# A change to a kernel

A Trainium2 kernel in raw Bass. Each change is traced through the code before it is run; then its result is given, and at the end why.

## The inputs

From the reference program:

~~~python
D_MODEL = 1024
BATCH = 1
SEQ = 256
DEPTH = 1
SSD_WIDTH = D_MODEL
ATTN_WIDTH = D_MODEL
MIX_WIDTH = SSD_WIDTH + ATTN_WIDTH
SSD_HEAD_DIM = 64
SSD_HEADS = SSD_WIDTH // SSD_HEAD_DIM
SSD_GROUPS = 2
SSD_HEADS_PER_GROUP = SSD_HEADS // SSD_GROUPS
SSD_STATE = 128
SSD_CONV = 4
SSD_CHUNK = 128
SSD_CONV_DIM = SSD_WIDTH + 2 * SSD_GROUPS * SSD_STATE
ATTN_HEAD_DIM = 64
ATTN_HEADS = ATTN_WIDTH // ATTN_HEAD_DIM
KV_HEADS = 4
Q_PER_KV = ATTN_HEADS // KV_HEADS
KV_WIDTH = KV_HEADS * ATTN_HEAD_DIM
CMP_BLOCK = 32
CMP_STRIDE = 16
CMP_HIDDEN = 256
SLC_BLOCK = 64
SLC_TOPK = 16
WINDOW = 512
Q_BLOCK = 64
ROPE_THETA = 10000.0
N_GATES = 3
PEER_HEADS = 8
PEER_KEYS = 128
PEER_EXPERTS = PEER_KEYS * PEER_KEYS
PEER_KEY_DIM = 256
PEER_TOPK = 16
PEER_TOKEN_BLOCK = 128
DN_ALPHA = (2 * DEPTH) ** 0.25
DN_BETA = (8 * DEPTH) ** -0.25
LN_EPS = 1e-5
RMS_EPS = 1e-5
NEG_INF = -1e30
BIG = 1e30
IN_PROJ_DIM = sum(SPLIT_SIZES)
kernel_name = "hymba_ssd_nsa_peer_deepnorm"
~~~

The reference program's inputs, by name, type and shape:

~~~text
x: float32 [1, 256, 1024]
w_in: float32 [1, 1024, 5184]
conv_w: float32 [1, 4, 1536]
conv_b: float32 [1, 1536]
dt_bias: float32 [1, 16]
a_log: float32 [1, 16]
d_skip: float32 [1, 16]
ssd_norm_w: float32 [1, 1024]
cmp_pos_k: float32 [1, 32, 64]
cmp_w1_k: float32 [1, 2048, 256]
cmp_w2_k: float32 [1, 256, 64]
cmp_pos_v: float32 [1, 32, 64]
cmp_w1_v: float32 [1, 2048, 256]
cmp_w2_v: float32 [1, 256, 64]
attn_norm_w: float32 [1, 1024]
w_out: float32 [1, 2048, 1024]
ln1_g: float32 [1, 1024]
ln1_b: float32 [1, 1024]
peer_w_query: float32 [1, 1024, 2048]
peer_sub_keys: float32 [1, 8, 2, 128, 128]
peer_u: float32 [1, 16384, 1024]
peer_v: float32 [1, 16384, 1024]
ln2_g: float32 [1, 1024]
ln2_b: float32 [1, 1024]
~~~

## The kernel

This version passes the check below. Parts that the changes do not touch are left out, as marked.

~~~python
import itertools
import math
from contextlib import ExitStack
import numpy as np
import concourse.bass as bass
from concourse import mybir
P = 128
D = 1024
T = 256
NT = T // P
KD = D // P
NH = 16
# ... lines 13 to 17 left out
NCONV = CONV_C // P
# ... lines 19 to 24 left out
PH = 8
NKEY = 128
TOPK = 16
NEXP = NKEY * NKEY
# ... lines 29 to 31 left out
BELOW = -3e38
# ... lines 33 to 35 left out
TM_W = sum(n for _, n in TM_PIECES)
TM_Q = Q0 - DT0
TM_KV = KC0 - DT0
TM_G = TM_KV + G0 - KS0
C_ID, C_TRI, C_STRICT, C_MASK = 0, 128, 256, 384
C_ROPE = 512
C_CROPE = C_ROPE + NT * 4 * HD
C_CBIAS = C_CROPE + 2 * HD
C_CVALID = C_CBIAS + NT * NCMP
C_IOTA = C_CVALID + NT * NCMP
C_HEAD = C_IOTA + TOPK
C_ALL = C_HEAD + GQ
WSLOTS = 2
WPIECE = 4096
RING0 = 8
# ... lines 51 to 56 stand in the diff
PT_BANK = 2
Y_BANK = [4, 6]
DIAGS = 4
CHOOSE_STEPS = [2, 2, 2, 2, 2, 1, 2, 1, 1, 1, 2, 1, 1, 1, 1]
NU = [NH // 2, NH]
QUERIES = [[(0, 0, 1), (0, 1, 1), (1, 0, 2), (2, 0, 1), (2, 1, 1), (3, 0, 1), (3, 1, 1)], [(n, 0, 2) for n in range(4)]]
EARLY = 3
def step_tables():
    at = {eng: [[] for _ in range(NT * STEPS)] for eng in ("pe", "dve", "act")}
    def put(eng, k, what, *n):
        at[eng][k].append((what, *n))
    for u in range(1, NT * PH):
        for part in range(len(CHOOSE_STEPS)):
            put("dve", choice_step(u, part), "choose", u, part)
# ... lines 71 to 101 left out
    put("dve", 70, "taken")
# ... lines 103 to 106 left out
    for half in range(2):
# ... lines 108 to 128 left out
def choice_step(u, part):
    if u == 1:
        return part // 2
    if u == PH:
        return TOPK * u - 21 + max(part - 2, 0)
    return TOPK * u - 23 + part
def constants():
# ... lines 136 to 158 left out
    c[:, C_IOTA:C_IOTA + TOPK] = np.arange(TOPK)[None, :]
    c[:, C_HEAD:C_HEAD + GQ] = (np.arange(P)[:, None] // SLOT) == np.arange(GQ)[None, :]
    return c
def bank_plan():
    jobs, turn = {}, [0] * 8
    def add(bank, *name):
# ... lines 165 to 167 left out
    def rotate(*name):
        nonlocal k
        add(k % 6, *name)
# ... lines 171 to 176 left out
        for half in range(2):
# ... lines 178 to 207 left out
    def in_turn(banks, *names):
        for n, name in enumerate(names):
            add(banks[n % len(banks)], *name)
    def scores(i, u):
        add(S_BANKS[i][u % len(S_BANKS[i])], "S", i, u)
    def transposed(i, u):
        add(PT_BANK, "PT", i, u)
# ... lines 215 to 226 left out
    for n in range(2):
        add(Y_BANK[0] + n, "y", 0, n)
    turns = itertools.count()
    for items in step_tables()["pe"]:
        for what, *n in items:
            if what == "compressed":
                add(2, "sc", 1)
            elif what == "pcT":
                add(3, "pcT", 1)
# ... lines 236 to 248 left out
            elif what in ("q", "qpT", "s"):
                add(next(turns) % 4 if n[0] else 3, what, n[0], n[1])
    for n in range(2):
        add(Y_BANK[1] + n, "y", 1, n)
    return jobs
def layer(nc, x, xT, wts, conv, prm, normw, posT, w2, ln, skT, uv, const, out):
    fp = mybir.dt.float32
    u32 = mybir.dt.uint32
# ... lines 257 to 261 left out
    with ctx:
        def sb(name, shape, dt=fp):
            return ctx.enter_context(nc.sbuf_tensor(name, shape, dt))
        def sem(name):
            return ctx.enter_context(nc.semaphore(name))
        cst = sb("cst", [P, C_ALL])
        wring = sb("wring", [P, WSLOTS * WPIECE])
        ring2 = sb("ring2", [P, 2 * 2 * D])
        ring3 = sb("ring3", [P, 2 * 2 * D])
        late = sb("late", [P, NCONV * T + 4 * NT * D - 2 * D + NT * TM_W])
        x_sb = sb("x_sb", [P, NT, D])
        h_sb = x_sb
        B_tm = sb("B_tm", [P, NG, P])
        sk = sb("sk", [P, 2 * PH, NKEY])
        s_all = sb("s_all", [P, NT * PH * 2 * NKEY])
        lnw = sb("lnw", [P, 2, D])
        cw = sb("cw", [P, NCONV, TAPS + 1])
        pr = sb("pr", [P, 3, NH])
        nw = sb("nw", [P, 2 * KD])
        pos = sb("pos", [P, 2, CLEN // 2])
        w2s = sb("w2s", [P, 2, 2, HD])
        sg = sb("sg", [P, NT, 3 * NH])
        kcT = sb("kcT", [P, NKV, NCMP])
        kT = sb("kT", [P, 2, NKV, T])
        CBm = sb("CBm", [P, NG, P])
        dtb = sb("dtb", [P, 8, NT, NH])
        a_sb = sb("a_sb", [P, NT, NH])
        ea = sb("ea", [P, NT, 2, NH])
        st = sb("st", [P, 64])
        bn = sb("bn", [P, 2, 6])
        bna = sb("bna", [P, 2])
        nmx = sb("nmx", [P, 2 * NH])
        lsum = sb("lsum", [P, 2 * NH])
        coef = sb("coef", [P, 2 * NH])
        cst1 = sb("cst1", [P, 4, NH])
        ident_h = sb("ident_h", [P, P], mybir.dt.bfloat16)
        cmask_h = sb("cmask_h", [P, 4, P], mybir.dt.bfloat16)
        tmp = sb("tmp", [P, 7664])
        def view(at, *shape, src=None, parts=P):
            size = math.prod(shape)
            v = (tmp if src is None else src)[0:parts, at:at + size]
            if len(shape) == 1:
                return v
            names = "abcd"[:len(shape)]
            kw = {n: s for n, s in zip(names[1:], shape[1:])}
            return v.rearrange(f"p ({' '.join(names)}) -> p {' '.join(names)}", **kw)
        xc = view(0, NCONV, T, src=late)
        at_x = NCONV * T
        x_tm = view(at_x, NT, D, src=late)
        zs = view(at_x + NT * D, NT, D, src=late)
        S0 = view(at_x + 2 * NT * D, D, src=late)
        Vbd = view(at_x + (2 * NT + 1) * D, NKV, GQ, HD, src=late)
        tm = view(at_x + (2 * NT + 2) * D, NT, TM_W, src=late)
# ... lines 315 to 317 left out
        flat = s_all
# ... lines 319 to 326 left out
        xdt = view(4096, D)
        xdd = view(5120, D)
        w1v = [home.rearrange("p a n -> p (a n)").rearrange("p (c n) -> p c n", n=CHID) for home in (x_sb[:, :, :], sk[:, :, :])]
        ymixes = [s_all[:, i * 2 * D:(i + 1) * 2 * D] for i in range(NT)]
        qrs = [view(i * D, NH, HD, src=ring2) for i in range(NT)]
        qt = view(NT * D, NH, HD, src=ring2)
        squares = view((NT + 1) * D, D, src=ring2)
# ... lines 334 to 336 left out
        q_pair = view(2 * D, NH // 2, P, src=ring3)
        kc_pair = view(3 * D, NKV, 2, NCMP, src=ring3)
# ... lines 339 to 345 left out
        mixTs = [[view(512 * n, 4, P, src=late) for n in range(4)],
# ... lines 347 to 350 left out
        r1s = [view(at_x + 2 * NT * D, D, src=late), view(4096, D)]
        junks = [view(at_x, D, src=late), view(5120, D)]
        at_tm = at_x + (2 * NT + 2) * D
        q_place = [at_tm + i * TM_W + TM_Q for i in range(NT)]
        kv_place = [at_tm + i * TM_W + TM_KV for i in range(NT)]
        hot = view(q_place[0], 2 * TOPK * TOPK, src=late)
        diag = view(q_place[0] + 512, DIAGS, HD, src=late)
        halves = view(q_place[0] + 768, HD, src=late)
        alphas = view(q_place[0] + 832, HD, src=late)
        ks2 = view(q_place[1] + 256, 2, NKEY, src=late)
        cand = view(q_place[1] + 512, TOPK * TOPK, src=late)
        cand2 = view(q_place[1] + 768, TOPK * TOPK, src=late)
        top = view(kv_place[0] + 0, 2, TOPK, src=late)
        topif = view(kv_place[0] + 32, 2, TOPK, src=late)
        gtop = view(kv_place[0] + 64, TOPK, src=late)
        pij = view(kv_place[0] + 80, 2, TOPK, src=late)
        eij = view(kv_place[0] + 112, 2, TOPK, src=late)
# ... lines 368 to 373 stand in the diff
        wact = view(kv_place[1] + 32, 2, 2, TOPK, src=late)
        acc2 = view(4096, D)
        outb = [view(5120, D), view(6144, D)]
# ... lines 377 to 383 stand in the diff
        cmask = cst[:, C_MASK:C_MASK + P]
        full = [sem(f"bank{b}_full") for b in range(8)]
        free = [sem(f"bank{b}_free") for b in range(8)]
        w_here = [sem(f"w_here{s}") for s in range(WSLOTS)]
        first_here = [sem(f"first_here{c}") for c in range(5)]
        c_here = sem("c_here")
        x_here = sem("x_here")
        xT_here = [sem(f"xT_here{h}") for h in range(4)]
        prm_here = sem("prm_here")
        sk_here = sem("sk_here")
        ln_here = sem("ln_here")
        dve_step = sem("dve_step")
        act_step = sem("act_step")
# ... lines 397 to 424 left out
        mask_ready = sem("mask_ready")
        nm_ready = sem("nm_ready")
        p_ready = sem("p_ready")
        pv_done = sem("pv_done")
        o_taken = sem("o_taken")
        kcr_ready = sem("kcr_ready")
        pc_zero = sem("pc_zero")
        pairs_zero = sem("pairs_zero")
        k_upper = sem("k_upper")
        choose_step = sem("choose_step")
        yssd_ready = sem("yssd_ready")
        h_ready = sem("h_ready")
        gs_ready = sem("gs_ready")
# ... lines 438 to 443 stand in the diff
        gw_step = sem("gw_step")
        gate_ready = sem("gate_ready")
        diag_ready = sem("diag_ready")
        halves_ready = sem("halves_ready")
        crossed = sem("crossed")
        out_ready = sem("out_ready")
        out_done = sem("out_done")
        def row(slot):
            home, n = ((late, slot), (ring2, slot - 4), (ring3, slot - 6), (wring, slot - 8))[(slot >= 4) + (slot >= 6) + (slot >= 8)]
            return home[:, n * 2 * D:(n + 1) * 2 * D]
        slots = [g % RING0 if g < SWITCH else (g - SWITCH + RING0) % RING for g in range(NT * STEPS)]
        def arrivals(g):
            return slots[:g + 1].count(slots[g])
        def last_use(g):
            return max((k for k in range(g) if slots[k] == slots[g]), default=None)
        def group_of(u):
            groups = QUERIES[u // PH]
            return next(g for g, (piece, first, heads) in enumerate(groups) if 2 * piece + first <= u % PH < 2 * piece + first + heads)
        def await_full(eng, *name):
            b, n = J[name]
            eng.wait_ge(full[b], n + 1)
            return ps[:, b, :]
# ... lines 466 to 473 left out
        def taken(ins, *name):
            ins.then_inc(free[J[name][0]], 1)
# ... lines 476 to 482 left out
        def add_position(eng, w):
            half = CSTRIDE // 2
            for kv in range(NKV):
                for m in range(2):
                    pairs = kd[:, w, kv, m * CSTRIDE:(m + NCMP) * CSTRIDE].rearrange("p (n c j) -> p j c n", c=half, j=2)[:, 0, :, :]
                    rows = slice(m * half, (m + 1) * half)
                    last = eng.tensor_tensor(Xc[:, w, rows, kv * NCMP:(kv + 1) * NCMP], pairs, bc(pos[:, w, rows], 2, NCMP), ALU.add)
            return last
        shapes = [("blocks", 4, KD, P)] * 4 + [("rows", KD, w) for _, w in TM_PIECES] + [("rows", KD, 512)] * 2
        shapes += [("rows", CLEN // 2, CHID)] * 2 + [("rows", 4, D)] * 4 + [("rows", KD, 512)] * 4
# ... lines 493 to 515 left out
        def _(sp):
            for k in range(len(pieces)):
# ... lines 518 to 524 left out
                if k == 4:
                    for half in range(2):
                        at = starts[13] + half * NT * D
                        sp.dma_start(w1v[half].rearrange("p c n -> p (c n)"), wts[:, at:at + NT * D]).then_inc(w1v_here, 16)
                if k == 15:
                    await_full(sp, "hid", 1)
                    sp.dma_start(x_sb[:, :, :], x.rearrange("(i p) n -> p i n", p=P)).then_inc(x_here, 16)
                    sp.dma_start(sk[:, :, :], skT).then_inc(sk_here, 16)
                    for j in range(2):
                        sp.dma_start(lnw[:, j, :], ln[j:j + 1, :].to_broadcast([P, D])).then_inc(ln_here, 16)
                if k == len(pieces) - 2:
                    sp.wait_ge(h_ready, 2 * NT)
                    for j in range(2):
                        sp.dma_start(lnw[:, j, :], ln[2 + j:3 + j, :].to_broadcast([P, D])).then_inc(ln_here, 16)
                if k >= WSLOTS:
# ... lines 540 to 542 left out
                    else:
                        await_full(sp, *end)
# ... lines 545 to 559 left out
            for i in range(NT):
                for half in range(2):
                    cols = slice(half * 512, (half + 1) * 512)
# ... lines 563 to 566 left out
        def _(pe):
# ... lines 568 to 616 left out
            def chunk_scores(i):
                cols = slice(i * P, (i + 1) * P)
# ... lines 619 to 626 left out
            def chunk_sums(i):
                cols = slice(i * P, (i + 1) * P)
# ... lines 629 to 745 left out
            def key_scores(i, n):
# ... lines 747 to 750 left out
                for c in range(2 * heads):
                    last = mm(o[:, c * NKEY:(c + 1) * NKEY], qpTs[i][n][:, c, :], sk[:, 4 * piece + 2 * first + c, :], start=True, stop=True)
# ... lines 753 to 891 left out
                query_part(0, n, 0, 1)
                query_transposes(0, n)
                key_scores(0, n)
            def quadrants(o, factor, values, start, stop):
                for t in range(2):
                    tokens = slice(t * HD, (t + 1) * HD)
                    for n in range(2):
                        last = mm(o[t][n * HD:(n + 1) * HD, :], factor[tokens, :], values[tokens, n * 512:(n + 1) * 512],
                                  start=start, stop=stop, skip_group_check=True)
                return last
            def weighted(g, o):
                if g == 0:
                    pe.wait_ge(halves_ready, 4)
# ... lines 905 to 910 stand in the diff
                    pe.wait_ge(o_taken, 2 * NT)
                o = [await_free(pe, "y", i, n) for n in range(2)]
                for g in range(STEPS * i, STEPS * (i + 1)):
                    weighted(g, o)
                    for what, *n in items_at["pe"][g]:
                        if what == "compressed":
                            tokens_here(1)
                            compressed_scores(1)
                        elif what == "pcT":
                            compressed_transposes(1)
                        elif what == "scores":
                            scores(1, *n)
                        elif what == "PT":
# ... lines 924 to 939 left out
        def _(act):
# ... lines 941 to 943 left out
            def link(ins):
                steps[0] += 1
                ins.then_inc(act_step, 1)
                act.wait_ge(act_step, steps[0])
            act.wait_ge(pads_zero, 1)
            for c in range(NCONV):
                o = await_full(act, "xbc", c)
                taken(f(xbcT[:, c, TAPS - 1:], o[:, 0:T], ACT.Copy), "xbc", c)
            for c in range(4):
                o = await_full(act, "cmp", c)
                w, kv = c // 2, 2 * (c % 2)
                for e in range(2):
                    rows = slice(e * HD, (e + 1) * HD)
                    f(kd[0:HD, w, kv + e, :], o[rows, 0:T], ACT.Copy)
                    last = f(kd[HD:P, w, kv + e, 0:T - 1], o[rows, 1:T], ACT.Copy)
                taken(last, "cmp", c)
# ... lines 960 to 962 left out
            for i in range(NT):
                for half in range(2):
                    o = await_full(act, "xT", i, half)
                    taken(f(x_tm[:, i, half * 512:(half + 1) * 512], o, ACT.Copy), "xT", i, half)
            o = await_full(act, "BT")
            taken(f(B_tm[:, :, :], o[:, 0:NG * P].rearrange("p (g n) -> p g n", g=NG), ACT.Copy), "BT")
            def token_rows(n):
                at = sum(width for _, width in TM_PIECES[:n])
                width = TM_PIECES[n][1]
                for i in range(NT):
                    o = await_full(act, "tm", n, i)
                    taken(f(tm[:, i, at:at + width], o[:, 0:width], ACT.Copy), "tm", n, i)
            def gate_rows(n):
                for i in range(NT):
                    o = await_full(act, "z", n, i)
                    taken(f(zs[:, i, n * 512:(n + 1) * 512], o, ACT.Silu), "z", n, i)
            def decays(i):
                for n in range(4):
                    o = await_full(act, "seg", i, n)
                    taken(f(E[:, 4 * n:4 * n + 4, :], o.rearrange("p (h l) -> p h l", h=4), ACT.Exp), "seg", i, n)
            token_rows(0)
            act.wait_ge(dt_in, 1)
            link(f(dtb[:, 2, :, :], dtb[:, 1, :, :], ACT.Exp))
# ... lines 986 to 988 left out
            o = await_full(act, "acs")
            taken(f(ea[:, :, :, :], o[:, 0:NT * 2 * NH].rearrange("p (i n h) -> p i n h", i=NT, n=2), ACT.Exp), "acs")
            decays(0)
            token_rows(2)
            for g in range(NG):
                o = await_full(act, "st", g)
                taken(f(S0[:, g * 512:(g + 1) * 512], o, ACT.Copy), "st", g)
# ... lines 996 to 1015 left out
            def query_pairs(i, pieces):
                for n in pieces:
                    o = await_full(act, "qT", i, n)
                    if i == 0:
                        taken(f(q_pair[:, 4 * n:4 * n + 4, :], o.rearrange("p (h t) -> p h t", h=4), ACT.Copy), "qT", i, n)
                    else:
                        taken(f(qT[HD:P, 4 * n:4 * n + 4, :], o[0:HD, :].rearrange("p (h t) -> p h t", h=4), ACT.Copy), "qT", i, n)
            def keys(i):
                for b in range(2):
                    o = await_full(act, "kT", i, b)
                    k_b = o[0:HD, :].rearrange("p (h t) -> p h t", h=NKV)
                    if i == 0:
                        f(k_pair[0:HD, :, 0, b, :], k_b, ACT.Copy)
                        taken(f(k_pair[HD:P, :, 1, b, :], k_b, ACT.Copy), "kT", i, b)
                    else:
                        taken(f(kT[HD:P, b, :, P:T], k_b, ACT.Copy), "kT", i, b)
# ... lines 1032 to 1034 left out
            def compressed_copy(i):
                o = await_full(act, "pcT", i)
                taken(f(PcT, o.rearrange("p (h t) -> p h t", h=NKV), ACT.Copy), "pcT", i)
            def exps(i, u):
# ... lines 1039 to 1041 left out
                o = await_full(act, "S", i, u)
                if u > AHEAD:
                    await_full(act, "PT", i, u - AHEAD - 1)
# ... lines 1045 to 1048 left out
                taken(last, "S", i, u)
            def weight_copy(i, u):
                o = await_full(act, "PT", i, u)
                if i * NU[0] + u >= 2:
                    act.wait_ge(pv_done, i * NU[0] + u - 1)
                taken(f(PTs[:, u % 2, :, :], o.rearrange("p (x t) -> p x t", x=4), ACT.Copy), "PT", i, u)
            def attention_squares(i):
                act.wait_ge(o_taken, 2 * (i + 1))
                rms_sum(ymixes[i][:, D:2 * D], 1, D, 12, squares if i < NT - 1 else xdd)
            def hidden_copy(i):
                for n in range(2):
                    o = await_full(act, "hT", i, n)
                    taken(f(hTails[i][:, 4 * n:4 * n + 4, :], o.rearrange("p (h t) -> p h t", h=4), ACT.Copy), "hT", i, n)
            def query_copy(i, n):
                o = await_full(act, "q", i, n)
                width = 256 * QUERIES[i][n][2]
                taken(f(qtoks[i][n][:, 0:width], o[:, 0:width], ACT.Copy), "q", i, n)
            def query_transposed_copy(i, n):
                o = await_full(act, "qpT", i, n)
                blocks = 2 * QUERIES[i][n][2]
                taken(f(qpTs[i][n][:, 0:blocks, :], o[:, 0:blocks * P].rearrange("p (h t) -> p h t", h=blocks), ACT.Copy), "qpT", i, n)
            def cross(i, part):
                if part == 0:
                    act.wait_ge(row_used, STEPS * (i + 1))
                there = slice((1 - part) * HD, (2 - part) * HD)
                f(acc2[there, part * 512:(part + 1) * 512], ps[part * HD:(part + 1) * HD, Y_BANK[i] + 1 - part, :], ACT.Copy).then_inc(crossed, 1)
            def key_scores_copy(i, n):
                piece, first, heads = QUERIES[i][n]
                o = await_full(act, "s", i, n)
                place_of = (i * PH + 2 * piece + first) * 2 * NKEY
                taken(f(s_all[:, place_of:place_of + heads * 256], o[:, 0:heads * 256], ACT.Copy), "s", i, n)
# ... lines 1080 to 1086 left out
            for w in range(2):
                o = await_full(act, "hid", w)
                taken(f(hg[:, w, :], o[w * HD:w * HD + NKV * NCMP, 0:CHID], ACT.Gelu), "hid", w)
            for w in range(2):
                o = await_full(act, "hidT", w)
                taken(f(hTs[:, w, :, :], o[:, 0:2 * NKV * NCMP].rearrange("p (c n) -> p c n", c=2), ACT.Copy), "hidT", w)
            exps(0, 0)
            o = await_full(act, "kcT")
            for e in range(2):
                f(kc_pair[e * HD:(e + 1) * HD, :, e, :], o[0:HD, 0:NKV * NCMP].rearrange("p (k n) -> p k n", k=NKV), ACT.Copy)
            taken(f(kcT[HD:P, :, :], o[0:HD, 0:NKV * NCMP].rearrange("p (k n) -> p k n", k=NKV), ACT.Copy), "kcT")
            exps(0, 1)
            exps(0, 2)
            compressed_exp(0)
            compressed_copy(0)
            for u in range(NU[0]):
                weight_copy(0, u)
                if u + AHEAD < NU[0]:
                    exps(0, u + AHEAD)
            attention_squares(0)
            root(12, 1, 2)
            query_pairs(1, range(2))
            root(24, 1, 3)
            query_pairs(1, range(2, 4))
            keys(1)
            hidden_copy(0)
# ... lines 1113 to 1119 stand in the diff
            for t in range(2):
                same = slice(t * HD, (t + 1) * HD)
                f(halves[same, :], ident[same, same], ACT.Copy).then_inc(halves_ready, 1)
                f(alphas[same, :], ident[same, same], ACT.Copy, scale=ALPHA).then_inc(halves_ready, 1)
            act.wait_ge(halves_ready, 4)
            for g in range(NT * STEPS):
                u, k = g // TOPK, g % TOPK
                e = u % 2
                act.wait_ge(dot_done, g + 1)
                f(wact[:, e, 0, k:k + 1], hdot[:, e, k:k + 1], ACT.Gelu).then_inc(w_step, 1)
                if k == 0:
                    act.wait_ge(gate_ready, u + 1)
                act.wait_ge(w_step, g + 1)
                f(wact[:, e, 1, k:k + 1], wact[:, e, 0, k:k + 1], ACT.Copy, scale=gate[:, e, k:k + 1]).then_inc(gw_step, 1)
# ... lines 1134 to 1137 left out
                for what, *n in items_at["act"][g]:
# ... lines 1139 to 1160 left out
                    elif what == "s":
                        key_scores_copy(*n)
# ... lines 1163 to 1166 left out
        def _(dve):
            V = nc.vector
            steps = [0]
            def link(ins):
                steps[0] += 1
                ins.then_inc(dve_step, 1)
                dve.wait_ge(dve_step, steps[0])
# ... lines 1174 to 1176 left out
            for c in range(NCONV):
                await_taken(dve, "xbc", c)
                link(V.tensor_scalar(xc[:, c, :], xbcT[:, c, 0:T], cw[:, c, 0:1], cw[:, c, TAPS:TAPS + 1], ALU.mult, ALU.add))
                for k in range(1, TAPS):
                    ins = V.scalar_tensor_tensor(xc[:, c, :], xbcT[:, c, k:k + T], cw[:, c, k:k + 1], xc[:, c, :], ALU.mult, ALU.add)
                    if k < TAPS - 1:
                        link(ins)
# ... lines 1184 to 1190 left out
            link(tt(dtb[:, 0, :, :], tm[:, :, 0:NH], bc(pr[:, 0, :], 1, NT), ALU.add))
# ... lines 1192 to 1194 left out
            def rope(i):
                for n in range(3):
                    await_taken(dve, "tm", n, i)
                q = heads(tm[:, i, TM_Q:TM_Q + D])
# ... lines 1199 to 1204 left out
                link(tt(qrs[i], q, bc(qc, 1, NH), ALU.mult))
                tt(qrs[i], qrs[i], qt, ALU.add).then_inc(qr_ready, 1)
            dve.wait_ge(c_here, 16)
            dve.wait_ge(dt_ln, 1)
            link(V.tensor_scalar(dtb[:, 4, :, :], dtb[:, 2, :, :], 1.0, None, ALU.add))
            link(V.tensor_scalar(dtb[:, 5, :, :], dtb[:, 4, :, :], -1.0, None, ALU.add))
            link(tt(dtb[:, 5, :, :], dtb[:, 2, :, :], dtb[:, 5, :, :], ALU.subtract))
            link(V.reciprocal(dtb[:, 4, :, :], dtb[:, 4, :, :]))
            link(tt(dtb[:, 5, :, :], dtb[:, 5, :, :], dtb[:, 4, :, :], ALU.mult))
            link(tt(dtb[:, 5, :, :], dtb[:, 5, :, :], dtb[:, 3, :, :], ALU.add))
            link(tt(dtb[:, 5, :, :], dtb[:, 5, :, :], dtb[:, 6, :, :], ALU.add))
# ... lines 1216 to 1223 left out
            def block_key_rope():
                o = await_full(dve, "kc")[0:NCMP, 0:NKV * HD].rearrange("p (k d) -> p k d", k=NKV)
                cr = cst[0:NCMP, C_CROPE:C_CROPE + 2 * HD]
                link(tt(kcr, o, bc(cr[:, 0:HD], 1, NKV), ALU.mult))
                tt(kcr2[:, :, 0:HD // 2], o[:, :, HD // 2:HD], bc(cr[:, HD:HD + HD // 2], 1, NKV), ALU.mult)
                taken(tt(kcr2[:, :, HD // 2:HD], o[:, :, 0:HD // 2], bc(cr[:, HD + HD // 2:2 * HD], 1, NKV), ALU.mult), "kc")
                await_taken(dve, "kc")
                tt(kcr, kcr, kcr2, ALU.add).then_inc(kcr_ready, 1)
            def block_values_apart():
                o = await_full(dve, "vc")
                for kv in range(NKV):
                    last = tt(Vbd[:, kv, :, :], bc(o[:, kv * HD:(kv + 1) * HD], 1, GQ), bc(cst[:, C_HEAD:C_HEAD + GQ], 2, HD), ALU.mult)
                taken(last, "vc")
            def statistics(src, half, at):
                ins = V.bn_stats(bn[:, half, :], src[:, half * 512:(half + 1) * 512])
                if half:
                    link(ins)
                    link(V.bn_aggr(bna[:, :], bn[:, :, :]))
                    V.tensor_scalar(st[:, at + 4:at + 5], bna[:, 1:2], EPS, None, ALU.add).then_inc(ms_ready, 1)
            def layer_norm(dst, src, scratch, at, value, ln_value, part, ready):
                if part == 0:
                    dve.wait_ge(ln_here, ln_value)
                    for half in range(2):
                        cols = slice(half * 512, (half + 1) * 512)
                        last = V.scalar_tensor_tensor(scratch[:, cols], src[:, cols], bna[:, 0:1], lnw[:, 0, cols], ALU.subtract, ALU.mult)
                    link(last)
                else:
                    dve.wait_ge(sd_ready, value)
                    link(V.reciprocal(st[:, at:at + 1], st[:, at + 8:at + 9]))
                    for half in range(2):
                        cols = slice(half * 512, (half + 1) * 512)
                        V.scalar_tensor_tensor(dst[:, cols], scratch[:, cols], st[:, at:at + 1], lnw[:, 1, cols], ALU.mult, ALU.add).then_inc(ready, 1)
# ... lines 1256 to 1260 left out
            def ssd_means():
                dve.wait_ge(sq_ready, NT)
                V.tensor_scalar(st[:, 4:8], st[:, 0:4], 1.0 / 512, EPS, ALU.mult, ALU.add).then_inc(ms_ready, 1)
            def ssd_norm(i):
                y, dst = x_tm[:, i, :], (x_tm[:, 0, :], ymixes[1])[i]
                if i == 0:
                    dve.wait_ge(sd_ready, 1)
                    link(V.reciprocal(st[:, 0:4], st[:, 8:12]))
# ... lines 1269 to 1272 left out
            def chunk_weights(i):
# ... lines 1274 to 1284 left out
                o = await_full(dve, "cb", i)[:, 0:NG * P].rearrange("p (g l) -> p g l", g=NG)
                taken(tt(CBm[:, :, :], o, bc(tri, 1, NG), ALU.mult), "cb", i)
# ... lines 1287 to 1292 left out
            def chunk_outputs(i):
                y = x_tm[:, i, :]
                dve.wait_ge(xdt_ready, i + 1)
                link(tt(heads(y), heads(y), bc(pr[:, 2, :], 2, HD), ALU.mult))
                for g in range(NG):
                    yg = y[:, g * 512:(g + 1) * 512]
                    o = await_full(dve, "yd", i, g)
                    taken(tt(yg, yg, o, ALU.add), "yd", i, g)
                    await_taken(dve, "yd", i, g)
                    if i:
                        o = await_full(dve, "yo", g)
                        t = xdd[:, g * 512:(g + 1) * 512]
                        taken(tt(heads(t), heads(o), bc(ea[:, 1, 0, 8 * g:8 * g + 8], 2, HD), ALU.mult), "yo", g)
                        await_taken(dve, "yo", g)
                        link(tt(yg, yg, t, ALU.add))
# ... lines 1308 to 1318 left out
            def mixer_transposed(i, half):
                for n in (2 * half, 2 * half + 1):
                    o = await_full(dve, "mT", i, n).rearrange("p (c t) -> p c t", c=4)
                    taken(tt(mixTs[i][n], o, bc(nw[:, 4 * n:4 * n + 4], 2, P), ALU.mult), "mT", i, n)
            def partial(i, half):
                dve.wait_ge(x_here, 16)
                o = await_full(dve, "mixS", i, half)
                cols = slice(half * 512, (half + 1) * 512)
                taken(V.scalar_tensor_tensor(x_sb[:, i, cols], x_sb[:, i, cols], ALPHA, o, ALU.mult, ALU.add), "mixS", i, half)
            def residual(i, half):
                if half == 0:
                    dve.wait_ge(sd_ready, 2 * i + 2)
                    link(V.reciprocal(st[:, 12:13], st[:, 20:21]))
                o = await_full(dve, "mixA", i, half)
                cols = slice(half * 512, (half + 1) * 512)
                taken(V.scalar_tensor_tensor(r1s[i][:, cols], o, st[:, 12:13], x_sb[:, i, cols], ALU.mult, ALU.add), "mixA", i, half)
# ... lines 1335 to 1338 left out
            iota = cst[:, C_IOTA:C_IOTA + TOPK]
            def choose(u, par, part):
                count = [sum(CHOOSE_STEPS[:part])]
                def step(ins):
                    count[0] += 1
                    ins.then_inc(choose_step, 1)
                    dve.wait_ge(choose_step, (u - 1) * sum(CHOOSE_STEPS) + count[0])
                cells = lambda ap: ap.rearrange("p (a b) -> p a b", b=TOPK)
                ks = s_all[:, u * 2 * NKEY:(u + 1) * 2 * NKEY].rearrange("p (c n) -> p c n", c=2)
                if part == 0:
                    await_taken(dve, "s", u // PH, group_of(u))
                    step(V.max(top[:, 0, 0:8], ks[:, 0, :]))
                    step(V.max_index(topi[:, 0, 0:8], top[:, 0, 0:8], ks[:, 0, :]))
                elif part == 1:
                    step(V.match_replace(ks2[:, 0, :], top[:, 0, 0:8], ks[:, 0, :], BELOW))
                    step(V.max(top[:, 0, 8:16], ks2[:, 0, :]))
                elif part == 2:
                    step(V.max_index(topi[:, 0, 8:16], top[:, 0, 8:16], ks2[:, 0, :]))
                    step(V.max(top[:, 1, 0:8], ks[:, 1, :]))
                elif part == 3:
                    step(V.max_index(topi[:, 1, 0:8], top[:, 1, 0:8], ks[:, 1, :]))
                    step(V.match_replace(ks2[:, 1, :], top[:, 1, 0:8], ks[:, 1, :], BELOW))
                elif part == 4:
                    step(V.max(top[:, 1, 8:16], ks2[:, 1, :]))
                    step(V.max_index(topi[:, 1, 8:16], top[:, 1, 8:16], ks2[:, 1, :]))
                elif part == 5:
                    V.tensor_copy(topif, topi[:, :, :])
                    grid = cand.rearrange("p (a b) -> p a b", a=TOPK)
                    step(tt(grid, bc(top[:, 0, :], 2, TOPK), bc(top[:, 1, :], 1, TOPK), ALU.add))
                elif part == 6:
                    step(V.max(gtop[:, 0:8], cand))
                    step(V.max_index(gpos[:, 0, 0:8], gtop[:, 0:8], cand))
                elif part == 7:
                    step(V.match_replace(cand2, gtop[:, 0:8], cand, BELOW))
                elif part == 8:
                    step(V.max(gtop[:, 8:16], cand2))
                    V.tensor_scalar(gsm[:, 0:1], gtop[:, 0:1], -1.0, None, ALU.mult).then_inc(gs_ready, 1)
                elif part == 9:
                    step(V.max_index(gpos[:, 0, 8:16], gtop[:, 8:16], cand2))
                elif part == 10:
                    V.tensor_scalar(gpos[:, 1, :], gpos[:, 0, :], 4, None, ALU.logical_shift_right)
                    step(V.tensor_scalar(gpos[:, 2, :], gpos[:, 0, :], TOPK - 1, None, ALU.bitwise_and))
                    step(V.tensor_copy(pij, gpos[:, 1:3, :]))
                elif part == 11:
                    step(tt(cells(hot), bc(pij.rearrange("p c k -> p (c k)"), 2, TOPK), bc(iota, 1, 2 * TOPK), ALU.is_equal))
                elif part == 12:
                    for c in range(2):
                        half = slice(c * TOPK * TOPK, (c + 1) * TOPK * TOPK)
                        last = tt(cells(hot[:, half]), cells(hot[:, half]), bc(topif[:, c, :], 1, TOPK), ALU.mult)
                    step(last)
# ... lines 1389 to 1394 stand in the diff
                    V.tensor_scalar(gate[:, par, :], gexp, gsm[:, 2:3], None, ALU.mult).then_inc(gate_ready, 1)
                assert count[0] == sum(CHOOSE_STEPS[:part + 1]), count
            def choose_first():
                count = [0]
                def step(ins):
                    count[0] += 1
                    ins.then_inc(first_step, 1)
                    dve.wait_ge(first_step, count[0])
                def experts(a, b):
                    half = slice(a, b)
                    n = b - a
                    cells = hot.rearrange("p (c k a) -> p c k a", c=2, k=TOPK)[:, :, half, :]
                    V.tensor_scalar(gpos[:, 1, half], gpos[:, 0, half], 4, None, ALU.logical_shift_right)
                    step(V.tensor_scalar(gpos[:, 2, half], gpos[:, 0, half], TOPK - 1, None, ALU.bitwise_and))
                    step(V.tensor_copy(pij[:, :, half], gpos[:, 1:3, half]))
                    step(tt(cells, bc(pij[:, :, half], 3, TOPK), bc(bc(iota, 1, n), 1, 2), ALU.is_equal))
                    for c in range(2):
# ... lines 1412 to 1424 stand in the diff
                step(tt(cand.rearrange("p (a b) -> p a b", a=TOPK), bc(top[:, 0, :], 2, TOPK), bc(top[:, 1, :], 1, TOPK), ALU.add))
                step(V.max(gtop[:, 0:8], cand))
                step(V.max_index(gpos[:, 0, 0:8], gtop[:, 0:8], cand))
                experts(0, 8)
                step(V.match_replace(cand2, gtop[:, 0:8], cand, BELOW))
                step(V.max(gtop[:, 8:16], cand2))
                V.tensor_scalar(gsm[:, 0:1], gtop[:, 0:1], -1.0, None, ALU.mult).then_inc(gs_ready, 1)
                step(V.max_index(gpos[:, 0, 8:16], gtop[:, 8:16], cand2))
                experts(8, 16)
                dve.wait_ge(ge_ready, 1)
                step(V.reciprocal(gsm[:, 2:3], gsm[:, 1:2]))
                V.tensor_scalar(gate[:, 0, :], gexp, gsm[:, 2:3], None, ALU.mult).then_inc(gate_ready, 1)
            def compressed_maxima(i):
                o = await_full(dve, "sc", i)[:, 0:NH * NCMP].rearrange("p (h n) -> p h n", h=NH)
                bias = cst[:, C_CBIAS + i * NCMP:C_CBIAS + (i + 1) * NCMP]
                taken(tt(Pe, o, bc(bias, 1, NH), ALU.add), "sc", i)
                await_taken(dve, "sc", i)
                link(V.tensor_reduce(cst1[:, 0, :], Pe, AX, ALU.max))
# ... lines 1443 to 1445 left out
            def compressed_weights(i):
                valid = cst[:, C_CVALID + i * NCMP:C_CVALID + (i + 1) * NCMP]
                dve.wait_ge(ce_ready, i + 1)
                link(V.tensor_reduce(cst1[:, 1, :], Pe, AX, ALU.add))
                dve.wait_ge(sg_ready, 1)
                link(tt(Pe, Pe, bc(valid, 1, NH), ALU.mult))
                link(V.reciprocal(cst1[:, 2, :], cst1[:, 1, :]))
                link(tt(cst1[:, 3, :], cst1[:, 2, :], gates(i)[:, :, 0], ALU.mult))
                dve.wait_ge(pc_zero, i + 1)
                tt(Pc[:, :, 0:NCMP], Pe, bc(cst1[:, 3, :], 2, NCMP), ALU.mult).then_inc(pc_ready, 1)
            def maxima(i, u):
                subs = 4 // (i + 1)
                o = await_full(dve, "S", i, u)
                V.tensor_reduce(nmx[:, subs * u:subs * (u + 1)], o.rearrange("p (x t) -> p x t", x=subs), AX, ALU.max, negate=True).then_inc(nm_ready, 1)
            def weights(i, u):
                subs = 4 // (i + 1)
                at = slice(subs * u, subs * (u + 1))
                heads = slice(subs // 2 * u, subs // 2 * (u + 1))
                await_taken(dve, "S", i, u)
                link(V.reciprocal(coef[:, at], lsum[:, at]))
                c = coef[:, at].rearrange("p (h b) -> p h b", b=2)
                link(tt(c, c, gates(i)[:, heads, 1:3], ALU.mult))
                P_u = Pb[:, u % (AHEAD + 1), :, :].rearrange("p x t -> p (x t)").rearrange("p (x t) -> p x t", x=subs)
                tt(P_u, P_u, bc(coef[:, at], 2, (i + 1) * P), ALU.mult).then_inc(p_ready, 1)
            def attention_taken(i):
                dve.wait_ge(pv_done, sum(NU[:i + 1]))
                y = ymixes[i][:, D:2 * D]
                for n in range(2):
                    V.tensor_copy(y[:, n * 512:(n + 1) * 512], ps[:, 6 + n, :]).then_inc(o_taken, 1)
            def attention_mean(i):
                dve.wait_ge(sq_ready, NT + i + 1)
                V.tensor_scalar(st[:, 16:17], st[:, 12:13], 1.0 / D, EPS, ALU.mult, ALU.add).then_inc(ms_ready, 1)
# ... lines 1478 to 1506 left out
            def finish(i, part):
                if part < 2:
                    if part == 0:
                        dve.wait_ge(row_used, STEPS * (i + 1))
                    same, cols = slice(part * HD, (part + 1) * HD), slice(part * 512, (part + 1) * 512)
                    link(V.tensor_copy(acc2[same, cols], ps[same, Y_BANK[i] + part, :]))
# ... lines 1513 to 1516 left out
            for g in range(NT * STEPS):
                i, u, k = g // STEPS, g // TOPK, g % TOPK
                e = u % 2
                dve.wait_ge(row_here[slots[g]], 16 * arrivals(g))
                u_row = row(slots[g])[:, 0:D]
                V.tensor_tensor_reduce(out=u_row, in0=u_row, in1=h_sb[:, i, :], scale=1.0, scalar=0.0,
                                       op0=ALU.mult, op1=ALU.add, accum_out=hdot[:, e, k:k + 1]).then_inc(dot_done, 1)
                for what, *n in items_at["dve"][g]:
# ... lines 1525 to 1536 left out
                    elif what == "taken":
# ... lines 1538 to 1551 left out
        def _(pool):
            G = nc.gpsimd
            steps = [0]
            def link(ins):
                steps[0] += 1
                ins.then_inc(pool_step, 1)
                pool.wait_ge(pool_step, steps[0])
            G.memset(xbcT[:, :, 0:TAPS - 1], 0.0).then_inc(pads_zero, 1)
            G.memset(hTr.rearrange("p c k g n -> p (c k g n)"), 0.0).then_inc(hTr_zero, 1)
# ... lines 1561 to 1563 left out
            add_position(G, 1).then_inc(X_ready[1], 1)
            pool.wait_ge(c_here, 16)
            G.tensor_copy(ident_h[:, :], ident)
            G.tensor_copy(cmask_h[:, :, :], bc(cmask, 1, 4)).then_inc(mask_ready, 1)
            await_full(pool, "seg", 1, 3)
            G.memset(k_pair.rearrange("p k e b t -> p (k e b t)"), 0.0)
            G.memset(kc_pair.rearrange("p k e n -> p (k e n)"), 0.0).then_inc(pairs_zero, 1)
            for i in range(NT):
                for n in range(3, len(TM_PIECES)):
                    await_taken(pool, "tm", n, i)
                if i:
                    for b in range(2):
                        await_full(pool, "kT", i - 1, b)
# ... lines 1577 to 1580 left out
                for b, dst in enumerate((kr, kr2)):
                    src = tm[:, i, TM_KV + 512 * b:TM_KV + 512 * b + NKV * HD].rearrange("p (h d) -> p h d", d=HD)
                    G.tensor_tensor(krt[:, :, 0:HD // 2], src[:, :, HD // 2:HD], bc(ksin[:, 0:HD // 2], 1, NKV), ALU.mult)
                    G.tensor_tensor(krt[:, :, HD // 2:HD], src[:, :, 0:HD // 2], bc(ksin[:, HD // 2:HD], 1, NKV), ALU.mult)
                    link(G.tensor_tensor(dst, src, bc(kc, 1, NKV), ALU.mult))
                    G.tensor_tensor(dst, dst, krt, ALU.add).then_inc(kr_ready, 1)
                    pool.wait_ge(kr_ready, 2 * i + b + 1)
                if i:
                    await_full(pool, "pcT", i - 1)
                    for b in range(2):
                        await_taken(pool, "kT", 0, b)
                        last = G.tensor_copy(kT[HD:P, b, :, 0:P], k_pair[HD:P, :, 1, b, :])
                    last.then_inc(k_upper, 1)
                    pool.wait_ge(k_upper, 1)
                else:
                    pool.wait_ge(ssd_used, 1)
                G.memset(Pc.rearrange("p h n -> p (h n)"), 0.0).then_inc(pc_zero, 1)
# ... lines 1598 to 1612 stand in the diff
    rows = lambda a: np.asarray(a).reshape(-1, P, a.shape[1]).transpose(1, 0, 2).reshape(P, -1)
    parts = []
    for at in (XBC0, XBC0 + 512, XBC0 + 1024, KC0):
        parts += [rows(b) for b in by_block(w_in[:, at:at + 512], 4)]
    parts += [rows(w_in[:, at:at + w]) for at, w in TM_PIECES]
    parts += [rows(w_in[:, Z0 + 512 * n:Z0 + 512 * (n + 1)]) for n in range(2)]
    parts += [rows(w) for w in w1]
    parts += [rows(w_out[512 * n:512 * (n + 1)]) for n in range(4)]
    parts += [rows(wq[:, 512 * n:512 * (n + 1)]) for n in range(4)]
    return np.concatenate(parts, 1)
def arrange(x, w_in, conv_w, conv_b, dt_bias, a_log, d_skip, ssd_norm_w, cmp_pos_k, cmp_w1_k, cmp_w2_k,
            cmp_pos_v, cmp_w1_v, cmp_w2_v, attn_norm_w, w_out, ln1_g, ln1_b, peer_w_query, peer_sub_keys,
            peer_u, peer_v, ln2_g, ln2_b):
    a = lambda v: np.asarray(v)[0]
    return {
# ... lines 1628 to 1635 left out
        "skT": a(peer_sub_keys).reshape(2 * PH, NKEY, P).transpose(2, 0, 1),
        "uv": np.concatenate([a(peer_u), a(peer_v)], axis=1), "const": constants(),
    }
def kernel(**inputs):
# ... lines 1640 to 1644 left out
    out = nc.dram_tensor("out", (T, D), mybir.dt.float32, kind="ExternalOutput").ap()
    layer(nc, *args, out)
    r = run_bass_kernel_spmd(nc, [arrays], core_ids=[0])
    return r.results[0]["out"].reshape(1, T, D)
~~~

## The check

Each version is built for the chip and then run in the instruction-level simulator with its race detector on. The run must end, and the outputs must be finite and agree with the reference within bounds. A version can fail by a data race, a semaphore race, a deadlock, NaN or inf, wrong values, a read of memory that it has not written, or a refusal by the build. The simulator fills memory that was never written with NaN and refuses most reads of bytes that still belong to an earlier tile.

## Change 1, to the kernel above

~~~diff
--- before.py
+++ after.py
@@ -51,6 +51,7 @@
 RING = 10
 SWITCH = 160
 STEPS = PH * TOPK
+APART = 2
 FILL = {2: 3, 4: 4, 6: 5}
 AHEAD = 3
 S_BANKS = [[0, 1, 5], [0, 1]]
@@ -368,6 +369,7 @@
         gexp = view(kv_place[0] + 144, TOPK, src=late)
         gate = view(kv_place[0] + 160, 2, TOPK, src=late)
         gsm = view(kv_place[0] + 192, 4, src=late)
+        numbers = view(kv_place[0] + 196, APART, src=late)
         qtoks[0] += [view(kv_place[1] + 512, 256, src=late)] * (len(QUERIES[0]) - EARLY)
         qpTs[0] += [view(q_place[1], 2, P, src=late)] * (len(QUERIES[0]) - EARLY)
         hdot = view(kv_place[1], 2, TOPK, src=late)
@@ -377,7 +379,9 @@
         topi = sb("topi", [P, 2, TOPK], u32)
         gpos = sb("gpos", [P, 3, TOPK], u32)
         eidx = sb("eidx", [P, 2, TOPK], u32)
+        apart = sb("apart", [P, 2, APART], u32)
         ps = ctx.enter_context(nc.psum_tensor("ps", [P, 8, 512], fp))
+        uv_halves = uv.rearrange("e (h n) -> (e h) n", h=2)
         ident = cst[:, C_ID:C_ID + P]
         tri = cst[:, C_TRI:C_TRI + P]
         strict = cst[:, C_STRICT:C_STRICT + P]
@@ -438,6 +442,8 @@
         ge_ready = sem("ge_ready")
         idx_ready = sem("idx_ready")
         row_here = [sem(f"row_here{s}") for s in range(RING)]
+        values_here = [sem(f"values_here{n}") for n in range(APART)]
+        apart_ready = sem("apart_ready")
         row_used = sem("row_used")
         dot_done = sem("dot_done")
         w_step = sem("w_step")
@@ -905,6 +911,8 @@
                 if g % STEPS == 0:
                     quadrants(o, alphas, h_sb[:, g // STEPS, :], True, False)
                 pe.wait_ge(diag_ready, g + 1)
+                if g >= NT * STEPS - APART:
+                    pe.wait_ge(values_here[g - NT * STEPS + APART], 16)
                 quadrants(o, diag[:, g % DIAGS, :], row(slots[g])[:, D:2 * D], False, (g + 1) % STEPS == 0).then_inc(row_used, 1)
             for i in range(NT):
                 if i:
@@ -1113,7 +1121,8 @@
             for n in range(EARLY):
                 query_copy(0, n)
                 query_transposed_copy(0, n)
-                key_scores_copy(0, n)
+                if n:
+                    key_scores_copy(0, n)
                 if n == 1:
                     soft(0)
             act.wait_ge(qr_ready, 1)
@@ -1389,6 +1398,11 @@
                 elif part == 13:
                     step(V.tensor_reduce(eij.rearrange("p c k -> p (c k)"), cells(hot), AX, ALU.add))
                     V.scalar_tensor_tensor(eidx[:, par, :], eij[:, 0, :], float(NKEY), eij[:, 1, :], ALU.mult, ALU.add).then_inc(idx_ready, 1)
+                    if u == NT * PH - 1:
+                        last = slice(TOPK - APART, TOPK)
+                        link(V.scalar_tensor_tensor(numbers, eij[:, 0, last], float(NKEY), eij[:, 1, last], ALU.mult, ALU.add))
+                        for half in range(2):
+                            V.tensor_scalar(apart[:, half, :], numbers, 2.0, float(half), ALU.mult, ALU.add).then_inc(apart_ready, 1)
                 else:
                     dve.wait_ge(ge_ready, u + 1)
                     step(V.reciprocal(gsm[:, 2:3], gsm[:, 1:2]))
@@ -1412,13 +1426,21 @@
                         last = tt(cells[:, c], cells[:, c], bc(topif[:, c, :], 1, n), ALU.mult)
                     step(last)
                     step(V.tensor_reduce(eij[:, :, half], cells, AX, ALU.add))
-                    V.scalar_tensor_tensor(eidx[:, 0, half], eij[:, 0, half], float(NKEY), eij[:, 1, half], ALU.mult, ALU.add).then_inc(idx_ready, 1)
-                ks = s_all[:, 0:2 * NKEY].rearrange("p (c n) -> p c n", c=2)
+                    rest = slice(max(a, 1), b)
+                    V.scalar_tensor_tensor(eidx[:, 0, rest], eij[:, 0, rest], float(NKEY), eij[:, 1, rest], ALU.mult, ALU.add).then_inc(idx_ready, 1)
+                ks = await_full(dve, "s", 0, 0)[:, 0:2 * NKEY].rearrange("p (c n) -> p c n", c=2)
+                for c in range(2):
+                    step(V.max(top[:, c, 0:8], ks[:, c, :]))
+                for c in range(2):
+                    last = V.max_index(topi[:, c, 0:8], top[:, c, 0:8], ks[:, c, :])
+                step(last)
+                step(V.tensor_copy(topif[:, :, 0:1], topi[:, :, 0:1]))
+                V.scalar_tensor_tensor(eidx[:, 0, 0:1], topif[:, 0, 0:1], float(NKEY), topif[:, 1, 0:1], ALU.mult, ALU.add).then_inc(idx_ready, 1)
+                for c in range(2):
+                    last = V.match_replace(ks2[:, c, :], top[:, c, 0:8], ks[:, c, :], BELOW)
+                taken(last, "s", 0, 0)
                 await_taken(dve, "s", 0, 0)
                 for c in range(2):
-                    step(V.max(top[:, c, 0:8], ks[:, c, :]))
-                    V.max_index(topi[:, c, 0:8], top[:, c, 0:8], ks[:, c, :])
-                    step(V.match_replace(ks2[:, c, :], top[:, c, 0:8], ks[:, c, :], BELOW))
                     step(V.max(top[:, c, 8:16], ks2[:, c, :]))
                     step(V.max_index(topi[:, c, 8:16], top[:, c, 8:16], ks2[:, c, :]))
                 V.tensor_copy(topif, topi[:, :, :])
@@ -1598,15 +1620,23 @@
             for g in range(NT * STEPS):
                 u, k = g // TOPK, g % TOPK
                 if k == 0:
-                    pool.wait_ge(idx_ready, u + 1 + (u > 0))
-                elif g == TOPK // 2:
-                    pool.wait_ge(idx_ready, 2)
+                    pool.wait_ge(idx_ready, u + 1 + 2 * (u > 0))
+                elif g in (1, TOPK // 2):
+                    pool.wait_ge(idx_ready, 2 + (g > 1))
                 if g == SWITCH:
                     await_full(pool, "q", NT - 1, 3)
                 before = last_use(g)
                 if before is not None:
                     pool.wait_ge(row_used, before + 1)
-                G.indirect_dma_start(row(slots[g]), None, uv, bass.IndirectOffsetOnAxis(eidx[:, u % 2, k:k + 1], 0)).then_inc(row_here[slots[g]], 16)
+                if g < NT * STEPS - APART:
+                    G.indirect_dma_start(row(slots[g]), None, uv, bass.IndirectOffsetOnAxis(eidx[:, u % 2, k:k + 1], 0)).then_inc(row_here[slots[g]], 16)
+                else:
+                    n = g - NT * STEPS + APART
+                    pool.wait_ge(apart_ready, 2)
+                    G.indirect_dma_start(row(slots[g])[:, 0:D], None, uv_halves, bass.IndirectOffsetOnAxis(apart[:, 0, n:n + 1], 0)).then_inc(row_here[slots[g]], 16)
+            for n in range(APART):
+                slot = slots[NT * STEPS - APART + n]
+                G.indirect_dma_start(row(slot)[:, D:2 * D], None, uv_halves, bass.IndirectOffsetOnAxis(apart[:, 1, n:n + 1], 0)).then_inc(values_here[n], 16)
 _INPUTS = ["x", "xT", "wts", "conv", "prm", "normw", "posT", "w2", "ln", "skT", "uv", "const"]
 def pieces_of(w_in, w1, w_out, wq):
     by_block = lambda a, m: [np.asarray(a)[:, c * P:(c + 1) * P] for c in range(m)]
~~~

### Trace

1. Hunks in order.
 - `APART = 2`.
 - `numbers`, a view of 2 floats at `kv_place[0] + 196`.
 - `apart`, SBUF u32 [128, 2, 2], and `uv_halves`, the table seen as twice as many rows of 1024.
 - Semaphores `values_here[0..1]` and `apart_ready`.
 - PE: a wait on `values_here` for the last two rows.
 - ACT: `key_scores_copy(0, 0)` is skipped.
 - DVE `choose`, part 13, u = 15: writes `numbers`, then `apart`.
 - DVE `choose_first`: reads the scores from the PSUM bank of "s",0,0, writes `eidx[:, 0, 0:1]` early, frees the bank itself.
 - Pool: new `idx_ready` counts, and the last two gathers split into halves.

2. Space. The printed `sb` tensors are added in 4-byte words, taking HD = 64, 15 compressed blocks and TM_W = 16 + 1024 + 1024 + 48 = 2112; these constants are inferred, since their lines are left out. `late` is 3072 + 8192 − 2048 + 4224 = 13440. With `cst` 1232, rings 16384, `tmp` 7664 and the rest, the total before is about 53110 words, 212440 bytes. `apart` adds 16, giving 212456. Rounding each tensor to 32 bytes adds about 88. Against 224 − 16 = about 208 KiB, or about 212,800 bytes, about 300 remain. It fits, narrowly, under those inferences.

3. Does `numbers` overlap a live view? `gsm` is `kv_place[0] + 192` with 4 floats, 192 to 195. `numbers` is 196 and 197. The other printed views at `kv_place[0]` end below 192, and `qtoks` is at `kv_place[1] + 512`. Disjoint, and written late in the step loop, long after `gsm` began using the same region.

4. `idx_ready` by hand. `choose_first` increments once after `eidx[:, 0, 0:1]`, once in `experts(0, 8)` and once in `experts(8, 16)`: three. `rest` is 1..8 in the first call and 8..16 in the second, so column 0 is not rewritten while Pool's gather may be reading it. Pool: g = 0 waits 1, g = 1 waits 2, g = 8 waits 2 + 1 = 3. For u = 1 the wait is 1 + 1 + 2 = 4, met by the increment of `choose(1)`. For u = 15 it is 18 = 3 + 15. All increments come from DVE in order. The count closes.

5. Is column 0 the right expert? The largest pair sum is the first of `top[:, 0]` plus the first of `top[:, 1]`, at grid position 0, so the number is `topi[:,0,0] * 128 + topi[:,1,0]`, as written. `gpos` column 0 still leads to the same pair.

6. DVE reading PSUM in `choose_first`. `await_full(dve, "s", 0, 0)` waits for the PE's last increment, then `ks` is the first 256 columns. QUERIES[0][0] = (0, 0, 1) has one head, so exactly 256 were written. `max`, `max_index` and `match_replace` take one PSUM tensor each; the Trainium skill limits a VectorE instruction to one PSUM tensor input and exempts the match-value pairs. `ks2` is in SBUF. Legal.

7. Hazards within it. `step(V.max...)` waits for each `top[:, c, 0:8]`. The two `max_index` are followed by `step(last)`, then `topif[:, :, 0:1]` is copied under `step`, then read. The Trainium skill says a same-engine read after write needs a semaphore; each such read has one. The two `match_replace` end in `taken(last, ...)`, and `await_taken(dve, "s", 0, 0)` follows before `ks2` is read. Could the later `V.tensor_copy(topif, topi[:, :, :])` overwrite `topif` column 0 under the early read? The awaited `taken` lies on a later instruction of the strict FIFO VectorE queue, which closes it.

8. Bank bookkeeping. Removing ACT's copy removes its `await_full` and its `taken`; DVE now supplies both for the same job, so the bank's `free` still grows by one. The next PE job in that bank awaits that free, so increments from ACT and DVE on that semaphore remain in job order. The copy also wrote `s_all[:, 0:256]`; `choose` runs for u = 1 to 15, and u = 1 reads from column 256, awaiting group 1, whose copy stays. No printed read of unit 0's place remains.

9. Did the old `await_taken` order anything else? `key_scores(0, 0)` multiplies `qpTs[0][0]`, which ACT copied just before. PE can have made the scores only after that copy, so earlier ACT work is still ahead of `top` and `ks2`. The exact PE wait is left out.

10. Cycle between PE, DVE and ACT? PE's n = 2 query needs the bank that DVE now frees. DVE frees it with nothing beyond "s",0,0 inside `choose_first`. `soft(0)` on ACT comes after n = 1's copies, and DVE waits for `ge_ready` only at the end, past `taken`. No cycle here. What DVE does directly before `choose_first` is in left-out lines, so a dependence there cannot be checked.

11. Part 13, u = 15. `step` counts one, matching CHOOSE_STEPS[13] = 1; `link` uses `dve_step`, so the assertion holds. `eij` is finished by `step`; `numbers` by `link`; then `apart` gets 2e and 2e + 1, at most 32767, exact in fp32. `apart_ready` reaches 2. The call runs at step 240 − 23 + 13 = 230, before Pool needs it at g = 254.

12. The split gathers. `uv` rows are U then V, 1024 each, so row 2e of `uv_halves` is U and 2e + 1 is V; the step per index is 1024. g = 254: slot (254 − 160 + 8) % 10 = 2, previous use 244, wait `row_used` ≥ 245. g = 255: slot 3, wait 246. The U halves increment `row_here` by 16, so `arrivals` still counts. The V halves are issued after both waits into columns D:2D, while DVE's in-place product touches only 0:D. Disjoint bytes.

13. Could PE read the V half early? `diag_ready` alone would not show that it landed, since DVE saw only U. PE adds `pe.wait_ge(values_here[g - NT * STEPS + APART], 16)`: index 0 for 254, 1 for 255. Each has its own semaphore and one DMA, so 16 means all landed. For V of 254 Pool needs row 245 used, which depends on neither of the last rows. No hang.

14. Weighing. Every printed count, place and wait closes. The riskiest new access is the matmul on the V halves, closed by the `values_here` wait; the remaining doubts are the left-out DVE order before `choose_first` and the narrow space. Forecast: it passes.

Verdict before the run: it passes the check (chance of passing: 84 in 100).

### Result

The version passed the check. It also gave the right result on a Trainium2 chip.

## Why change 1 passed

A near version failed with a semaphore race:

~~~text
SemaphoreRace: PE (I-2780) waits for semaphore $188 values_here >= 16, which can be met by Pool (I-8168) (incremented it to 16) and also by Pool (I-8171) (incremented it to 32): on hardware the wait may pass after either.
~~~

From that version to this one:

~~~diff
--- before.py
+++ after.py
@@ -443,5 +443,5 @@
         idx_ready = sem("idx_ready")
         row_here = [sem(f"row_here{s}") for s in range(RING)]
-        values_here = sem("values_here")
+        values_here = [sem(f"values_here{n}") for n in range(APART)]
         apart_ready = sem("apart_ready")
         row_used = sem("row_used")
@@ -913,5 +913,5 @@
                 pe.wait_ge(diag_ready, g + 1)
                 if g >= NT * STEPS - APART:
-                    pe.wait_ge(values_here, 16 * (g - NT * STEPS + APART + 1))
+                    pe.wait_ge(values_here[g - NT * STEPS + APART], 16)
                 quadrants(o, diag[:, g % DIAGS, :], row(slots[g])[:, D:2 * D], False, (g + 1) % STEPS == 0).then_inc(row_used, 1)
             for i in range(NT):
@@ -1637,5 +1637,5 @@
             for n in range(APART):
                 slot = slots[NT * STEPS - APART + n]
-                G.indirect_dma_start(row(slot)[:, D:2 * D], None, uv_halves, bass.IndirectOffsetOnAxis(apart[:, 1, n:n + 1], 0)).then_inc(values_here, 16)
+                G.indirect_dma_start(row(slot)[:, D:2 * D], None, uv_halves, bass.IndirectOffsetOnAxis(apart[:, 1, n:n + 1], 0)).then_inc(values_here[n], 16)
 _INPUTS = ["x", "xT", "wts", "conv", "prm", "normw", "posT", "w2", "ln", "skT", "uv", "const"]
 def pieces_of(w_in, w1, w_out, wq):
~~~

The change splits the last two gathers, and both V-half gathers are issued back to back on Pool, the second without a wait on the first. The easiest place to break is PE's knowledge of which V half has landed: `diag_ready` shows only that DVE used the U half.

In the near version both gathers incremented one `values_here`, and PE waited for `16 * (g - NT * STEPS + APART + 1)`, that is 16 at g = 254. The message names the result: PE's wait for `values_here >= 16` "can be met by Pool (I-8168) (incremented it to 16) and also by Pool (I-8171) (incremented it to 32)". The Trainium skill's DMA page gives the reason: a DMA's 16 increments come from engines that finish independently, so a second DMA's early increments can fill the first one's count, and the matmul could read part of a V half not yet landed.

Here `values_here` is a list, each gather does `.then_inc(values_here[n], 16)`, and PE waits on `values_here[g - NT * STEPS + APART]` for 16: index 0 at g = 254, 1 at g = 255. One DMA feeds each semaphore, so 16 has one meaning. The rule comes from the message and the skill page. The passing run and the chip run agree; no chip run of the near version is shown.

The trace in hindsight. Step 13 decided it: each V half "has its own semaphore and one DMA, so 16 means all landed", the very point on which the near version failed.

Recounted: 254 and 255 fall in slots 2 and 3, waiting for 245 and 246; `idx_ready` ends at 18; part 13 of u = 15 runs at step 230.

Step 2 rests on inferred constants; its sum of 212456 bytes recounts under them, and the accepted build shows that the space sufficed. Steps 8, 9 and 10 rest partly on left-out lines (the wait for a freed bank, PE's wait, DVE's order before `choose_first`); the runs settle the doubts about deadlock and race for this version.

To carry over. When a gather is split and several of the new DMAs can be in flight together, check that each wait for one DMA's data is on a semaphore which no other in-flight DMA increments, unless the wait counts that DMA's increments too.
